# A change to a kernel

A Trainium2 kernel in raw Bass. Each change is traced through the code before it is run; then its result is given, and at the end why.

## The inputs

From the reference program:

~~~python
D_MODEL = 1024
BATCH = 1
SEQ = 512
DEPTH = 2
N_EVEN = (DEPTH + 1) // 2
N_ODD = DEPTH // 2
HGRN_HEADS = 4
HGRN_DK = 128
HGRN_DV = 128
HGRN_QK_WIDTH = HGRN_HEADS * HGRN_DK
HGRN_V_WIDTH = HGRN_HEADS * HGRN_DV
HGRN_CHUNK = 32
S5_WIDTH = D_MODEL // 2
S5_GROUP = 16
S5_GROUPS = S5_WIDTH // S5_GROUP
S5_STATE = 64
EVEN_PROJ = 2 * HGRN_QK_WIDTH + 2 * HGRN_V_WIDTH + S5_WIDTH
EVEN_MIX = HGRN_V_WIDTH + S5_WIDTH
GDN_HEADS = 8
GDN_DK = 128
GDN_DV = 128
GDN_QK = GDN_HEADS * GDN_DK
GDN_V = GDN_HEADS * GDN_DV
GDN_CONV = 4
GDN_CHUNK = 64
ODD_PROJ = 2 * GDN_QK + 2 * GDN_V + 2 * GDN_HEADS
PEER_HEADS = 8
PEER_NKEYS = 128
PEER_EXPERTS = PEER_NKEYS * PEER_NKEYS
PEER_DKEY = 256
PEER_DHALF = PEER_DKEY // 2
PEER_TOPK = 16
PEER_BLOCK = 128
RMS_EPS = 1e-6
L2_EPS = 1e-6
kernel_name = 'hybrid_hgrn2_s5_gdn_peer'
~~~

The reference program's inputs, by name, type and shape:

~~~text
x: float32 [1, 512, 1024]
norm_mix_w: float32 [2, 1024]
norm_ffn_w: float32 [2, 1024]
norm_out_w: float32 [1024]
ev_in_w: float32 [1, 1024, 2560]
ev_out_w: float32 [1, 1024, 1024]
hgrn_lb: float32 [2, 512]
hgrn_gn_w: float32 [1, 128]
s5_a_re: float32 [1, 32, 64]
s5_a_im: float32 [1, 32, 64]
s5_log_dt: float32 [1, 32]
s5_b_re: float32 [1, 32, 64, 16]
s5_b_im: float32 [1, 32, 64, 16]
s5_c_re: float32 [1, 32, 16, 64]
s5_c_im: float32 [1, 32, 16, 64]
s5_d: float32 [1, 32, 16]
s5_glu_w: float32 [1, 512, 512]
od_in_w: float32 [1, 1024, 4112]
od_out_w: float32 [1, 1024, 1024]
gdn_conv_w: float32 [1, 4, 3072]
gdn_a_log: float32 [1, 8]
gdn_dt_bias: float32 [1, 8]
gdn_gn_w: float32 [1, 128]
peer_wq: float32 [2, 1024, 2048]
peer_sub_keys: float32 [2, 2, 128, 128]
peer_u: float32 [2, 16384, 1024]
peer_v: float32 [2, 16384, 1024]
~~~

## The kernel

This version passes the check below. Parts that the changes do not touch are left out, as marked.

~~~python
import math
from contextlib import ExitStack
import concourse.bass as bass
from concourse import mybir
F32 = mybir.dt.float32
I32 = mybir.dt.int32
U32 = mybir.dt.uint32
ALU = mybir.AluOpType
ACT = mybir.ActivationFunctionType
AX = mybir.AxisListType
P = 128
D = 1024
T = 512
DC = D // P
TT = T // P
# ... lines 16 to 18 left out
ST = 16
GH = 8
PH = 8
NK = 128
# ... lines 23 to 32 left out
NS = 8
NS_LONG = 15
PAIRS = 4
HEADS = PH * TT
GT = 2 * P
ROUNDS = 2 * HEADS
ROUTE_SLOT = 9
# ... lines 40 to 52 left out
    def link(self, ins):
        self.k += 1
        ins.then_inc(self.sem, 1)
        self.eng.wait_ge(self.sem, self.base + self.k)
QUERY_AT = {1: (226, 242, 265, 270, 201, 210, 219, 235), 2: (482, 498, 521, 526, 477, 487, 492, 531)}
def query_at(gi, q):
# ... lines 59 to 65 stand in the diff
    return gi in QUERY_AT and q >= 4
def head_in_at(g, hd):
# ... lines 68 to 78 left out
def mixed_at(g):
    return state_at(g, ST) + 2
def first_at(m):
    return (264, 524)[m]
def spread(part):
    raw, at, by, rest, slots = SPREAD[part]
    def slot(t):
# ... lines 86 to 92 stand in the diff
    return back_at(m, p - 1) + 7 if p else first_at(m) + 11 + 6 * m
def z_at(m, c):
# ... lines 95 to 102 left out
    return 3 if p else 2.5
def out_at(gi):
# ... lines 105 to 111 stand in the diff
    _held = _uses.setdefault(slot_of(_i), [])
    SLOT_BEFORE[_i] = _held[-1] if _held else None
# ... lines 114 to 126 left out
def g_slot(g):
    return spread("even") if g else None
def weight_order():
    todo = []
# ... lines 131 to 142 left out
    for m in range(2):
        for p in range(4):
            for i in range(6):
                todo.append((spread(m)(front_at(m, p) + front_step(p) * i), 1, "m_mm", (4 * m + p) * 6 + i,
                             44 + 8 * (i // 2) + 2 * p + i % 2))
    todo.sort()
    return todo
WROUND = [int(x[0] // TOPK) for x in weight_order()]
# ... lines 151 to 157 stand in the diff
                todo += [(query_at(gi, q) + 1.5, "q", gi, q), (query_at(gi, q) + 4.5, "sc", gi, q)]
    for t in range(1, 2 * TT):
        todo += [(rows_at(t, i), "x", t, i) for i in range(8)]
    for t in range(2 * TT):
        todo += [(finish_at(t, i), "hy", t, i) for i in range(3)]
# ... lines 163 to 172 left out
class Paced:
    def __init__(self, start, steps, slot=None, first=0):
        self.start, self.steps, self.slot = start, steps, slot or (lambda t: t)
        self.due = self.slot(start + first)
    def upto(self, now):
        while self.due <= now:
            step = next(self.steps, None)
            self.due = math.inf if step is None else self.slot(self.start + step)
def trunk(nc, xT, wall, glu_w, s5_b, s5_bt, s5_c, small, uv_tab, out):
    ctx = ExitStack()
    with ctx:
# ... lines 184 to 192 left out
        mean_d = sb("mean_d", [P, P])
# ... lines 194 to 203 left out
        ps = [xps[i // 2][:, i % 2, :] for i in range(4)]
        ps += [ctx.enter_context(nc.psum_tensor(f"ps{i}", [P, T], F32)) for i in range(4, 8)]
        def region(at, *shape):
            n = 1
            for x in shape:
                n *= x
            assert at + n <= ARENA, (at, n)
            v = arena[:, at:at + n]
            if len(shape) == 2:
                return v.rearrange("p (a b) -> p a b", a=shape[0])
            if len(shape) == 3:
                return v.rearrange("p (a b c) -> p a b c", a=shape[0], b=shape[1])
            return v
# ... lines 217 to 219 left out
        norm_w = small_in("norm_w").rearrange("p (n k) -> p n k", k=DC)
# ... lines 221 to 224 left out
        eps_col = cols[:, 0:1]
        tab_c, tab_s = region(28160, ST, P), region(30208, ST, P)
        bw, baw = region(32256, 2, 4, P), region(33280, 2, 4, P)
        uT = region(34304, 4, GT)
        mixh = region(35328, HG, GT)
        turn_x, turn_y, turn_b = (region(36352 + GT * i, GT) for i in range(3))
        sg = region(36352, 4, GT)
# ... lines 232 to 235 left out
        bT, abT = region(18432, 2, 4, P), region(19456, 2, 4, P)
        tab_t = region(20480, 2, ST * 64)
        prod = [region(22528 + T * i, ST, 32) for i in range(4)]
        bmask = region(24576, P)
        place4 = region(42248, 4, 32)
# ... lines 241 to 247 stand in the diff
        turn_back = cols[:, 512:544].rearrange("p (s w) -> p s w", w=2)
        x_last = cols[:, 544:576].rearrange("p (s w) -> p s w", w=2)
# ... lines 250 to 286 left out
        sc = region(0, PH + 2, 2 * NK)
# ... lines 288 to 290 left out
        xn = region(7680, DC, GT)
# ... lines 292 to 302 left out
        hm = region(26112, DC, GT)
# ... lines 304 to 323 left out
        trt, nrt = rt[:, 0:GT], rt[:, GT:T]
# ... lines 325 to 331 left out
        def heads2(x):
            return x.rearrange("p (e t) -> p e t", e=2)
        def tiles4(x):
            return x.rearrange("p (j x) -> p j x", j=4)
        def tl(j):
            return slice(P * j, P * j + P)
        def own_tokens(gi):
            return slice(GT * (gi % 2), GT * (gi % 2) + GT)
# ... lines 340 to 378 left out
        arrived = [sem(f"arrived{i}") for i in range(NS_LONG)]
# ... lines 380 to 384 left out
        def _(sp):
            sp.dma_start(consts[:, :], small).then_inc(s["small_loaded"], 16)
            sp.dma_start(h[:, :, own_tokens(0)], xT[:, :, own_tokens(0)]).then_inc(x_loaded[0], 16)
# ... lines 388 to 397 left out
            sp.dma_start(h[:, :, own_tokens(1)], xT[:, :, own_tokens(1)]).then_inc(x_loaded[1], 16)
            sp.dma_start(glu_w2[0], glu_w).then_inc(s["glu_loaded"], 16)
# ... lines 400 to 414 left out
            for r in range(ROUNDS + 1):
# ... lines 416 to 426 left out
                if r == 7:
                    sp.wait_ge(s["e_mm"], 40)
                    sp.dma_start(glu_w2[1], glu_w).then_inc(s["glu_loaded"], 16)
# ... lines 430 to 441 left out
        def _(pool):
            own = Chain(pool, s["pool_own"])
# ... lines 444 to 459 left out
            def gather(g, k):
                at = g * TOPK + k
# ... lines 462 to 468 stand in the diff
                    pool.wait_ge(s["v_free"], SLOT_BEFORE[at] // 2 * 2 + 2)
                pool.indirect_dma_start(
# ... lines 471 to 473 left out
            for r in range(ROUNDS):
                if r == 14:
                    row = zT[:, 0, 0:P].bitcast(I32)
                    col = zT[:, 0, P:2 * P].bitcast(I32)
                    pool.wait_ge(s["xn_ready"], 2)
                    pool.iota(row, [[0, P]], base=0, channel_multiplier=1)
                    pool.iota(col, [[1, P]], base=0, channel_multiplier=0).then_inc(s["const_pool"], 1)
                for k in range(TOPK):
# ... lines 482 to 500 stand in the diff
                    pe.wait_ge(w_arrived[n % NSLOT], 16 * (n // NSLOT + 1))
                for k in range(4 * half, 4 * half + 4):
# ... lines 503 to 510 left out
            def query(gi, q, c):
                if c == 0:
                    side_free(("q", gi, q))
                    pe.wait_ge(s["xn_ready"], gi + 1)
                for half in range(2):
                    weights("q_mm", QUERY_N[gi, q] * 2 + c, half, side[:, GT * c:GT * c + GT],
                            [xn[:, k, :] for k in range(DC)])
            def scores(gi, q):
                side_free(("sc", gi, q))
                for j in range(4):
                    mm = pe.matmul(side[:, tl(j)], pq[:, j % 2, tl(j // 2)], keys[:, gi // 2, j % 2, :],
# ... lines 522 to 528 stand in the diff
                    if k % 4 == 3:
                        mm.then_inc(s["rows_mm"], 1)
# ... lines 531 to 535 left out
            def to_rows(t, i):
                side_free(("x", t, i))
                pe.wait_ge(s["xn_ready"], t // 2 + 1)
# ... lines 539 to 552 left out
                                   stop=True, skip_group_check=True)
                mm.then_inc(s["ids_mm"], 1)
            def values(g, b):
                at = g * TOPK + 2 * b
                pe.wait_ge(s["w_ready"], 8 * g + b + 1)
                if b == 0 and g and g % PH == 0:
                    pe.wait_ge(s["y_copied"], g // PH)
                for half in range(2):
                    for j in range(2):
                        c = (block_of(2 * b + j) + 2 * half) % 4
                        mm = pe.matmul(ps[4 + half][32 * c:32 * c + 32, :], wdiag[:, b % PAIRS, j, :],
                                       pair_row(at + j, 1)[:, T * half:T * half + T],
                                       start=(g % PH == 0 and b % 4 == 0), stop=False, skip_group_check=True)
# ... lines 566 to 610 left out
            def u_rows(g):
                for i in range(4):
                    yield proj_at(g, ("u", i)) - proj_at(g, ("u", 0))
                    if i == 0:
                        pe.wait_ge(s["hm_ready"], 2 * g + 1)
                    if g == 0 and i:
                        pe.wait_ge(s["u_ready"], i)
                    if g and i == 0:
                        pe.wait_ge(s["rows_done"], 10)
                    if g and i >= 2:
                        pe.wait_ge(s["u_ready"], 4 + i - 1)
                    proj(g, ("u", i), 0, u_bank(g, i))
                    yield proj_at(g, ("u", i)) - proj_at(g, ("u", 0)) + 1.5
                    if i == 0:
                        pe.wait_ge(s["hm_ready"], 2 * g + 2)
                    proj(g, ("u", i), 1, u_bank(g, i))
            def pair_weights():
                pe.wait_ge(s["ab_ready"], 1)
                for i in range(2):
                    for q in range(4):
                        mm = pe.transpose(ps[(2, 7)[i]][:, tl(q)], abT[:, i, q, :], ident[:, :])
                    mm.then_inc(s["ab_tr"], 1)
                for q in range(4):
                    for i in range(2):
                        mm = pe.matmul(ps[3][:, tl(q)], bT[:, i, q, :],
                                       cw[:, i, 4 * q:4 * q + 4, :].rearrange("p a b -> p (a b)"),
                                       start=(q + i == 0), stop=(i == 1), skip_group_check=True)
                mm.then_inc(s["k0_mm"], 1)
                yield 0
# ... lines 640 to 698 left out
            def head_in(g, hd):
                n = 4 * g + hd
                b0, b1 = head_banks(g, hd)
                for j in range(4):
                    yield 3 * j
                    if j == 0 and g == 0 and hd >= 2:
                        pe.wait_ge(s["mixh_ready"], n - 1)
                    if j == 0 and g:
                        if hd:
                            pe.wait_ge(s["mixh_ready"], n)
                        else:
                            pe.wait_ge(s["u_ready"], 8)
# ... lines 711 to 756 left out
            def first_rows(t, part, chunks):
                banks = ((ps[6], ps[1]), (ps[2], ps[4]))[t]
                for c in chunks:
                    if part[0] == 0:
                        pe.wait_ge(s["first_w"], 16 * (4 if c < 4 else DC))
                    for k in part:
                        mm = pe.matmul(banks[c // 4][:, tl(c % 4)], first_w[c][:, k, :], mix[0][k][:, tl(t)],
                                       start=(c % 4 == 0 and k == 0), stop=(k == DC - 1), skip_group_check=True)
# ... lines 765 to 783 stand in the diff
            def first_scores(hd):
                side_free(("sc", 0, -1 - hd))
                for j in range(2):
# ... lines 787 to 792 stand in the diff
                for hd in range(2):
                    for c in range(2):
                        if hd + c:
                            yield 0.5 * (2 * hd + c)
                        n, at = WSLOT["q_mm", 2 * hd + c], GT * c + P * hd
                        for k in range(DC):
                            mm = pe.matmul(side[:, at:at + P], wring[:, n % NSLOT, k, :], xn[:, k, tl(1)],
                                           start=(k == 0), stop=(k == DC - 1), skip_group_check=True)
                        mm.then_inc(s["q_mm"], 1)
                yield 3
                side_free(("sc", 0, 0))
                for j in range(4):
                    mm = pe.matmul(side[:, tl(j)], pq[:, j % 2, tl(j // 2)], keys[:, 0, j % 2, :], start=(j == 0),
                                   stop=(j == 3), skip_group_check=True)
                mm.then_inc(s["side_mm"], 1)
            def rows_ahead():
                pe.wait_ge(s["u_ready"], 4)
                pe.wait_ge(s["mixh_ready"], 2)
                first_rows(0, (0, 1), range(4))
                yield 6
                pe.wait_ge(s["mixh_ready"], 3)
                first_rows(0, (2,), range(4))
                first_rows(0, (0, 1), range(4, DC))
# ... lines 816 to 845 stand in the diff
                for n in range(4):
                    o = ps[2 + n // 2][:, GT * (n % 2):GT * (n % 2) + GT]
                    for k in range(4):
                        mm = pe.matmul(o, glu_w2[1][:, k, P * n:P * n + P], uT[:, k, :], start=(k == 0), stop=(k == 3),
                                       skip_group_check=True)
                    if n % 2:
                        mm.then_inc(s["s5_glu"], 1)
                        if n == 1:
                            yield 1
            def gates_in(m):
                yield 10.5
                pe.wait_ge(s["tile_normed"], m + 1)
                if m:
                    pe.wait_ge(s["xn_ready"], 3)
# ... lines 860 to 1044 left out
            def out_rows(gi):
                z = out_step(gi)
                if gi >= 2:
# ... lines 1048 to 1054 stand in the diff
                    if c % 2 == 0 and c >= 4:
                        pe.wait_ge(s["out_added"], 4 * gi + c // 2 - 1)
# ... lines 1057 to 1059 left out
                for i in range(4):
                    yield 8 * z + 1 + i
                    pe.wait_ge(s["hsq_ready"], 4 * gi + i + 1)
                    for e in range(2):
                        mm = pe.matmul(ps[2][:, 0:GT], mean_d[:, :], hsq[gi - 1][i][:, GT * e:GT * e + GT],
# ... lines 1065 to 1075 stand in the diff
            paced += [Paced(back_at(m, p), back(m, p), spread(m)) for m in range(2) for p in range(4)]
            paced += [Paced(front_at(m, p), front(m, p), spread(m)) for m in range(2) for p in range(4)]
            paced += [Paced(out_at(gi), out_rows(gi), out_slot(gi)) for gi in range(1, 4)]
            for x in range(-360, 0):
# ... lines 1080 to 1103 stand in the diff
            for r in range(ROUNDS + 1):
                for x in range(2 * TOPK):
# ... lines 1106 to 1127 left out
        def _(act):
            own = Chain(act, s["act_own"])
            def squares(g):
                act.wait_ge(x_loaded[g], 16)
                for i in range(2):
                    act.activation((halves, halves1)[g][:, 4 * i:4 * i + 4, :], h[:, 4 * i:4 * i + 4, own_tokens(g)],
                                   ACT.Square).then_inc(s["sq_ready"], 1)
# ... lines 1135 to 1148 stand in the diff
            act.wait_ge(s["masks_built"], 1)
            squares(0)
            act.wait_ge(s["s5_theta"], 2)
            act.activation(cols[:, 32:48], cols[:, 32:48], ACT.Exp).then_inc(s["s5_trig_exp"], 1)
            act.activation(cols[:, 4:12], cols[:, 4:12], ACT.Exp).then_inc(s["s5_trig_exp"], 1)
# ... lines 1154 to 1158 left out
            def mark(ins):
                own.k += 1
                ins.then_inc(own.sem, 1)
            def settled():
                act.wait_ge(own.sem, own.base + own.k)
# ... lines 1164 to 1166 left out
            def scores(gi, q):
                act.wait_ge(s["side_mm"], SIDE_MM["sc", gi, q])
                if kept_apart(gi, q):
                    act.wait_ge(s["ids_ready"], 2 * PH * gi - PH + q + 1)
                elif q > 1:
                    act.wait_ge(s["ids_ready"], 2 * PH * gi + q - 1)
                elif gi:
                    act.wait_ge(s["ids_ready"], 2 * PH * (gi - 1) + PH + q + 1)
# ... lines 1175 to 1184 left out
            def to_rows(t, i):
                act.wait_ge(s["side_mm"], SIDE_MM["x", t, i])
                act.wait_ge(s["dot_done"], PH * TOPK * t - TOPK + 8 * (i // 4) + 7 + i // 2 % 2)
                act.activation(xrep[:, i // 2, T * (i % 2):T * (i % 2) + T], side[:, :],
                               ACT.Copy).then_inc(s["side_done"], 1)
            def soft(g):
                act.wait_ge(s["soft_in"], g + 1)
                act.activation(soft_e, sel_v, ACT.Exp, bias=soft_m, accum_out=soft_s).then_inc(s["soft_exp"], 1)
            def gelus(g, b):
# ... lines 1194 to 1203 left out
                for n in two:
                    m = act.activation(wdiag[:, b % PAIRS, n % 2, :], wdiag[:, b % PAIRS, n % 2, :], ACT.Copy,
                                       scale=gate[g % 2][:, n:n + 1])
                m.then_inc(s["w_ready"], 1)
            def y_rows(t):
                act.wait_ge(s["v_free"], (t + 1) * PH * TOPK)
# ... lines 1210 to 1216 left out
            def finish_last(i):
# ... lines 1218 to 1224 left out
                else:
                    act.wait_ge(s["tile_normed"], TT)
                    root = trt[:, tl(t % 2)]
                    own.link(act.activation(root, ps[1][:, 0:P], ACT.Ln, bias=eps_col))
                    act.activation(root, root, ACT.Exp, scale=-0.5).then_inc(s["tile_root"], 1)
            def finish(t, i):
# ... lines 1231 to 1238 left out
                else:
# ... lines 1240 to 1242 left out
                    root = trt[:, tl(t % 2)]
                    act.activation(root, side[:, 0:P], ACT.Ln, bias=eps_col).then_inc(s["side_done"], 1)
                    act.wait_ge(s["side_done"], SIDE["hy", t, i] + 1)
                    act.activation(root, root, ACT.Exp, scale=-0.5).then_inc(s["tile_root"], 1)
            def decay_rate():
                act.activation(na, small_in("ab")[:, 0:GH], ACT.Exp).then_inc(s["s5_trig_exp"], 1)
            def u_rows(g):
                for i in range(4):
                    yield proj_at(g, ("u", i)) - proj_at(g, ("u", 0)) + 3
                    act.wait_ge(s["e_mm"], PROJ_N[g, ("u", i)] + 1)
                    act.activation(uT[:, i, :], u_bank(g, i), ACT.Copy).then_inc(s["u_ready"], 1)
            def pair_weights():
                for i in range(2):
                    act.wait_ge(s["ab_tr"], i + 1)
                    act.activation(baw[:, i], ps[(2, 7)[i]][:, :].rearrange("p (q t) -> p q t", q=4),
                                   ACT.Copy).then_inc(s["baw_ready"], 1)
                yield 0
            def head_in(g, hd):
# ... lines 1261 to 1264 left out
                act.wait_ge(s["e_mm"], PROJ_N[g, (hd, 0)] + 1)
                act.activation(head_kd(g, hd), b0[:, lo], ACT.Sigmoid).then_inc(s["hg_f"], 1)
# ... lines 1267 to 1269 left out
                act.activation(head_key(g, hd), head_kd(g, hd), ACT.Identity, scale=noml[:, hd:hd + 1],
                               bias=oml[:, hd:hd + 1])
                act.activation(head_cum(g, hd), head_kd(g, hd), ACT.Ln, scale=oml[:, hd:hd + 1],
                               bias=lbv[:, hd:hd + 1]).then_inc(s["hg_ln"], 1)
                yield 6.5
                act.wait_ge(s["e_mm"], PROJ_N[g, (hd, 1)] + 1)
                act.activation(head_q(g, hd), b1[:, lo], ACT.Silu).then_inc(s["hg_q"], 1)
                yield 9.5
                act.wait_ge(s["e_mm"], PROJ_N[g, (hd, 2)] + 1)
                act.activation(head_v(g, hd), b0[:, lo], ACT.Copy).then_inc(s["hg_v"], 1)
                yield 12.5
                act.wait_ge(s["e_mm"], PROJ_N[g, (hd, 3)] + 1)
                act.activation(head_gate(g, hd), b1[:, lo], ACT.Silu).then_inc(s["hg_g"], 1)
            def head(g, hd):
# ... lines 1284 to 1290 left out
                act.activation(head_ke(g, hd), cum, ACT.Exp, scale=-1.0).then_inc(s["hg_exp"], 1)
                act.activation(kd, kd, ACT.Exp)
                act.activation(totH[:, hd, :], cum.rearrange("p (c l) -> p c l", l=HC)[:, :, HC - 1],
                               ACT.Exp).then_inc(s["hg_exp"], 1)
# ... lines 1295 to 1303 left out
                root = head_ke(g, hd)
                own.link(act.activation(root, b1[:, lo], ACT.Ln, bias=eps_col))
                act.activation(root, root, ACT.Exp, scale=-0.5).then_inc(s["hg_root"], 1)
            def first_glu():
                act.wait_ge(s["s5_ysum"], 3)
                act.activation(uT[:, 0:3, :], uT[:, 0:3, :], ACT.Gelu).then_inc(s["s5_gelu"], 1)
# ... lines 1310 to 1328 stand in the diff
                act.wait_ge(s["q_first"], hd + 1)
                act.activation(pq[:, :, 0:P], side[:, :].rearrange("p (c t) -> p c t", c=2)[:, :, 0:P],
                               ACT.Copy).then_inc(s["side_done"], 1)
            def first_scores(hd):
                act.wait_ge(s["side_mm"], SIDE_MM["sc", 0, -1 - hd])
                act.activation(sc[:, hd, :], side[:, 0:GT], ACT.Copy).then_inc(s["side_done"], 1)
            def two_heads():
                act.wait_ge(s["q_mm"], 4)
                act.activation(pq, side[:, :].rearrange("p (c t) -> p c t", c=2), ACT.Copy).then_inc(s["side_done"], 1)
                yield 1.5
                act.wait_ge(s["side_mm"], SIDE_MM["sc", 0, 0])
                act.activation(sc[:, 2:4, :], side[:, :].rearrange("p (g k) -> p g k", g=2),
                               ACT.Copy).then_inc(s["side_done"], 1)
            def glu(g):
                act.wait_ge(s["s5_ysum"], 8)
                act.activation(uT, uT, ACT.Gelu).then_inc(s["s5_gelu"], 1)
                for i in range(2):
                    yield 2.5 + i
                    act.wait_ge(s["s5_glu"], 2 * g + i + 1)
                    act.activation(sg[:, 2 * i:2 * i + 2, :], heads2(ps[2 + i][:, :]),
                                   ACT.Sigmoid).then_inc(s["s5_sig"], 1)
            def gates_in(m):
                yield 14.5
                act.wait_ge(s["ba_mm"], m + 1)
                act.activation(beta_c, ps[2][:, 0:32].rearrange("p (t x) -> p t x", t=2)[:, :, 0:GH],
                               ACT.Sigmoid).then_inc(s["beta_ready"], 1)
# ... lines 1355 to 1357 left out
                act.activation(gt1, gt1, ACT.Ln, bias=ones[:, 0:1]).then_inc(s["a_ln"], 1)
# ... lines 1359 to 1363 left out
                act.activation(kbe_c, both[:, 0], ACT.Exp).then_inc(s["cols_exp"], 1)
                yield 20.5
                act.wait_ge(s["scale_cols"], m + 1)
                act.activation(tail_c, tail_c, ACT.Exp).then_inc(s["tail_exp"], 1)
            def front(m, p):
                n, step = 4 * m + p, front_step(p)
                for i in range(3):
# ... lines 1371 to 1383 left out
                    for e in range(2):
                        mm = act.activation(heads2(conv[i])[:, e, :], src[:, e, :], ACT.Copy,
                                            scale=conv_w[:, GH * i + 2 * p + e, 3:4])
# ... lines 1387 to 1398 left out
                    act.activation(raw[i][:, 0:T], raw[i][:, 0:T], ACT.Exp, scale=-0.5).then_inc(s["l2_root"], 1)
            def z_in(m):
                for i in range(4):
# ... lines 1402 to 1410 left out
                    act.activation(dst, heads2(ps[z_banks(m)[i]][:, :]), ACT.Silu).then_inc(s["z_done"], 1)
            def back(m, p):
# ... lines 1413 to 1419 left out
                act.activation(qdT, ps[1][:, :], ACT.Exp).then_inc(s["gq_exp"], 1)
# ... lines 1421 to 1423 left out
                for j in range(4):
                    mm = act.activation(lmT[:, tl(j)], ps[1][:, tl(j)], ACT.Relu, scale=-1.0,
                                        bias=dec_c[:, j % 2, hd[j]:hd[j] + 1])
                own.link(mm)
                act.activation(lmT, lmT, ACT.Exp, scale=-1.0).then_inc(s["lm_exp"], 1)
# ... lines 1429 to 1435 left out
                for j in range(4):
                    mm = act.activation(ktail[:, tl(j)], ps[1][:, tl(j)], ACT.Copy,
                                        scale=tail_c[:, j % 2, hd[j]:hd[j] + 1])
# ... lines 1439 to 1441 left out
                for j in range(4):
                    mm = act.activation(vb[:, tl(j)], ps[0][:, tl(j)], ACT.Copy,
                                        scale=beta_c[:, j % 2, hd[j]:hd[j] + 1])
# ... lines 1445 to 1464 left out
                act.activation(kbT, ps[3][:, :], ACT.Copy, scale=-1.0).then_inc(s["kc_ready"], 1)
                for t in range(2):
# ... lines 1467 to 1469 left out
                    act.activation(vnew, heads2(ps[2][:, 0:GT]), ACT.Copy).then_inc(s["vn_ready"], 1)
# ... lines 1471 to 1477 left out
                act.activation(xs, xs, ACT.Exp, scale=-0.5).then_inc(s["g_root"], 1)
            def out_rows(gi):
                z = out_step(gi)
                for i in range(4):
                    yield 2 * z * i + z + 3
                    act.wait_ge(s["out_added"], 4 * gi + i + 1)
                    act.activation(heads2(hsq[gi - 1][i]), h[:, 2 * i:2 * i + 2, own_tokens(gi)],
                                   ACT.Square).then_inc(s["hsq_ready"], 1)
                yield 8 * z + 5.5
                act.preload_act_table_set(ROOT_SET)
                act.wait_ge(s["hsum"], gi + 2)
# ... lines 1489 to 1498 stand in the diff
            paced += [Paced(front_at(m, p), front(m, p), spread(m)) for m in range(2) for p in range(4)]
            paced += [Paced(out_at(gi), out_rows(gi), out_slot(gi)) for gi in range(1, 4)]
# ... lines 1501 to 1507 stand in the diff
                first_tokens(i)
            soft(0)
            first_query(1)
# ... lines 1511 to 1517 stand in the diff
            for r in range(ROUNDS + 1):
                done = r // PH - 1 if r % PH == 0 and r else None
# ... lines 1520 to 1543 left out
        def _(dve):
            own = Chain(dve, s["dve_own"])
# ... lines 1546 to 1562 left out
            def norm_apply(n, root, src, dst, ks):
                for k in ks:
                    m = stt(dst[:, k, :], src[:, k, :], norm_w[:, n, k:k + 1], root, ALU.mult, ALU.mult)
                return m
# ... lines 1567 to 1604 left out
            def mixer_in(g):
                dve.wait_ge(s["root_ready"], g + 1)
# ... lines 1607 to 1613 stand in the diff
                    pc, psn = cols[:, 96 + 32 * m:112 + 32 * m], cols[:, 112 + 32 * m:128 + 32 * m]
# ... lines 1615 to 1695 left out
            def states(g):
# ... lines 1697 to 1700 left out
                for st in range(ST):
# ... lines 1702 to 1716 left out
                    tt(zy, bu, sin, ALU.mult).then_inc(s["s5_xy"], 1)
                    yield at + 0.5
                    dve.wait_ge(s["s5_xy"], n + 1)
# ... lines 1720 to 1735 left out
                    if g and st >= 2:
                        dve.wait_ge(s["s5_y"], ST + st // 2 * 2)
# ... lines 1738 to 1752 left out
            def head(g, hd):
# ... lines 1754 to 1793 left out
                mark(stt(key, b0[:, 0:GT], gn_col[:, 0:1], ke, ALU.mult, ALU.mult))
                settled()
# ... lines 1796 to 1820 stand in the diff
            def settled():
                dve.wait_ge(own.sem, own.base + own.k)
            def route(g):
                keyed = score_rows(g // PH, g % PH).rearrange("p (c k) -> p c k", c=2)
                dve.wait_ge(s["side_done"], SIDE["sc", g // (2 * PH), {0: -1, 1: -2, PH: 0, PH + 1: 0}.get(g, g % PH)] + 1)
# ... lines 1826 to 1913 left out
            def tile_done(t):
                yield 10
                dve.wait_ge(s["tile_root"], t + 1)
                if t < TT:
                    m, n, root, src, dst = t // 2, 2, trt, h[:, :, own_tokens(t // 2)], hm
                    if m:
                        dve.wait_ge(s["z_mm"], 8)
                else:
                    n, root, src, dst = 4, trt[:, tl(t % 2)], h[:, :, tl(t % TT)], ysq
# ... lines 1923 to 2011 left out
            def back(m, p):
# ... lines 2013 to 2051 left out
                if m:
# ... lines 2053 to 2055 left out
                    tt(z, heads2(xs), z, ALU.mult).then_inc(s["mix1_ready"], 1)
# ... lines 2057 to 2059 left out
            def z_in(m):
                for i in range(4):
# ... lines 2062 to 2065 left out
                    tt(z, z, heads2(z_gate[i % 2]), ALU.mult).then_inc(s["mix1_ready"], 1)
            def out_rows(gi):
                z = out_step(gi)
                for i in range(4):
# ... lines 2070 to 2072 left out
                    tt(x, x, heads2(ps[i % 2][:, :]), ALU.add).then_inc(s["out_added"], 1)
                yield 8 * z + 6.5
                dve.wait_ge(s["h_root"], gi + 2)
                dve.wait_ge(s["out_added"], 4 * gi + 4)
# ... lines 2077 to 2081 left out
                mm.then_inc(s["xn_ready"], 1)
# ... lines 2083 to 2089 left out
            paced = [Paced(state_at(g, 0), states(g), g_slot(g)) for g in range(2)]
# ... lines 2091 to 2096 left out
            paced += [Paced(z_at(m, 0), z_in(m), spread(m)) for m in range(1)]
            paced += [Paced(back_at(m, p), back(m, p), spread(m)) for m in range(2) for p in range(4)]
            paced += [Paced(front_at(m, p), front(m, p), spread(m)) for m in range(2) for p in range(4)]
            paced += [Paced(out_at(gi), out_rows(gi), out_slot(gi)) for gi in range(1, 4)]
# ... lines 2101 to 2112 stand in the diff
            for r in range(ROUNDS + 1):
# ... lines 2114 to 2130 stand in the diff
                    for part in paced:
                        part.upto(TOPK * r + k + 0.5)
# ... lines 2133 to 2189 left out
~~~

## The check

Each version is built for the chip and then run in the instruction-level simulator with its race detector on. The run must end, and the outputs must be finite and agree with the reference within bounds. A version can fail by a data race, a semaphore race, a deadlock, NaN or inf, wrong values, a read of memory that it has not written, or a refusal by the build. The simulator fills memory that was never written with NaN and refuses most reads of bytes that still belong to an earlier tile.

## Change 1, to the kernel above

~~~diff
--- before.py
+++ after.py
@@ -59,7 +59,7 @@
     if gi in QUERY_AT:
         return QUERY_AT[gi][q]
     r = (-2, 14, 30, 46)[gi] + q
-    return 16 * r + (8 if r == 0 else 9 if r % 8 == 0 and r > 0 else 2)
+    return 16 * r + (12 if r == 0 else 9 if r % 8 == 0 and r > 0 else 2)
 QUERIES = sorted(((gi, q) for gi in range(4) for q in range(PH)), key=lambda x: query_at(*x))
 QUERY_N = {x: n for n, x in enumerate(QUERIES)}
 def kept_apart(gi, q):
@@ -86,7 +86,7 @@
         now = at + (t - raw) * by
         return now if now < rest else now + slots
     return slot
-SPREAD = {"even": (1, 8, 1.05, math.inf, 0), 0: (264, 264, 1.02, 380, 8), 1: (524, 524, 1.03, 637, 8)}
+SPREAD = {"even": (1, 11, 1.04, math.inf, 0), 0: (264, 264, 1.02, 380, 8), 1: (524, 524, 1.03, 637, 8)}
 def back_at(m, p):
     return first_at(m) + 32 + 6 * m + 34 * p
 def front_at(m, p):
@@ -105,7 +105,7 @@
     return (0, 126, z_at(0, DC) + 2, back_at(1, 3) + 34)[gi]
 LONG_FROM = 47 * TOPK
 def slot_of(at):
-    return at % NS if at < LONG_FROM else (at - LONG_FROM) % NS_LONG
+    return (at + 2) % NS if at < LONG_FROM else (at - LONG_FROM + 2) % NS_LONG
 SLOT_BEFORE, SLOT_USE = {}, {}
 _uses = {}
 for _i in range(ROUNDS * TOPK):
@@ -151,7 +151,7 @@
 WEIGHTS = [x[2:] for x in weight_order()]
 WSLOT = {(x[0], x[1]): n for n, x in enumerate(WEIGHTS)}
 def side_order():
-    todo = [(-10, "q", 0, -1), (-9, "sc", 0, -1), (-8, "q", 0, -2), (-7, "sc", 0, -2), (4.5, "q", 0, 0), (6.7, "sc", 0, 0)]
+    todo = [(-10, "q", 0, -1), (-9, "sc", 0, -1), (-8, "q", 0, -2), (-7, "sc", 0, -2), (8.5, "q", 0, 0), (10.7, "sc", 0, 0)]
     for gi in range(4):
         for q in range(PH):
             if gi or q > 1:
@@ -241,7 +241,7 @@
         glu_w2 = [region(13824, 4, T), region(26112, 4, T)]
         hstate = scr[:, 3, :].rearrange("p (a b) -> p a b", a=HG)
         halves = scr[:, :, :].rearrange("p a (b t) -> p (a b) t", b=2)
-        halves1 = region(0, DC, GT)
+        halves1 = region(26112, DC, GT)
         first_w = [region(9728 + 1024 * c if c < 4 else 17920 + 1024 * c, DC, P) for c in range(DC)]
         first_sq2 = [region(40200 + 1024 * t, DC, P) for t in range(2)]
         turn_pair = cols[:, 480:512].rearrange("p (s w) -> p s w", w=2)
@@ -462,7 +462,9 @@
                 if k == 0:
                     pool.wait_ge(s["ids_ready"], g + 1)
                     if g == 0:
-                        pool.wait_ge(s["first_mm"], 4)
+                        pool.wait_ge(s["first_mm"], 2)
+                if g == 0 and k in (4, 6):
+                    pool.wait_ge(s["first_mm"], 1 + k // 2)
                 if at == LONG_FROM:
                     pool.wait_ge(s["xn_ready"], 4)
                 if SLOT_BEFORE[at] is not None:
@@ -482,19 +484,16 @@
                     gather(r, k)
         @block.tensor
         def _(pe):
-            def norm_sum(g):
-                for k in range(DC):
+            def norm_sum(g, ks):
+                for k in ks:
                     if k % 4 == 0:
                         pe.wait_ge(s["sq_ready"], 2 * g + k // 4 + 1)
-                    mm = pe.matmul(ps[(2, 6)[g]][:, 0:GT], mean_d[:, :], (halves, halves1)[g][:, k, :], start=(k == 0),
+                    mm = pe.matmul(ps[(2, 0)[g]][:, 0:GT], mean_d[:, :], (halves, halves1)[g][:, k, :], start=(k == 0),
                                    stop=(k == DC - 1))
-                mm.then_inc(s["sum_ready"], 1)
+                if k == DC - 1:
+                    mm.then_inc(s["sum_ready"], 1)
             pe.wait_ge(s["const_pool"], 1)
-            norm_sum(0)
-            def second_norm():
-                pe.wait_ge(s["u_ready"], 4)
-                norm_sum(1)
-                yield 0
+            norm_sum(0, range(DC))
             def weights(stream, count, half, o, rhs, first=True):
                 n = WSLOT[stream, count]
                 if half == 0:
@@ -522,7 +521,8 @@
                                    start=(j == 0), stop=(j == 3), skip_group_check=True)
                 mm.then_inc(s["side_mm"], 1)
             def first_tokens():
-                pe.wait_ge(s["xn_first"], 1)
+                pe.wait_ge(s["xn_first"], 2)
+                pe.wait_ge(s["root_ready"], 2)
                 for k in range(DC):
                     mm = pe.matmul(ps[k // 4][:, tl(k % 4)], xn[:, k, tl(0)], ident[:, :], start=True, stop=True,
                                    skip_group_check=True)
@@ -765,19 +765,21 @@
                     if k == DC - 1 and c % 4 == 3:
                         mm.then_inc(s["first_mm"], 1)
             def first_sum(t):
-                for k in range(DC):
-                    if k % 4 == 0:
-                        pe.wait_ge(s["hsq_ready"], 2 * t + k // 4 + 1)
-                    mm = pe.matmul(ps[(3, 5)[t]][:, 0:P], mean_d[:, :], first_sq2[t][:, k, :], start=(k == 0),
-                                   stop=(k == DC - 1))
+                for n in range(DC):
+                    k = n if t == 0 else (n + 4) % DC
+                    if n % 4 == 0:
+                        pe.wait_ge(s["hsq_ready"], 2 * t + n // 4 + 1)
+                    mm = pe.matmul(ps[(3, 5)[t]][:, 0:P], mean_d[:, :], first_sq2[t][:, k, :], start=(n == 0),
+                                   stop=(n == DC - 1))
                 mm.then_inc(s["hsum"], 1)
             def first_query(hd):
                 side_free(("q", 0, -1 - hd))
-                pe.wait_ge(s["xn_first"], 1)
                 for c in range(2):
                     n = WSLOT["q_mm", 2 * hd + c]
                     pe.wait_ge(w_arrived[n % NSLOT], 16 * (n // NSLOT + 1))
                     for k in range(DC):
+                        if k % 4 == 0 and c == 0:
+                            pe.wait_ge(s["xn_first"], k // 4 + 1)
                         mm = pe.matmul(side[:, GT * c:GT * c + P], wring[:, n % NSLOT, k, :], xn[:, k, tl(0)],
                                        start=(k == 0), stop=(k == DC - 1), skip_group_check=True)
                 mm.then_inc(s["q_first"], 1)
@@ -787,6 +789,9 @@
                     mm = pe.matmul(side[:, tl(j)], pq[:, j, 0:P], keys[:, 0, j, :], start=(j == 0), stop=(j == 1),
                                    skip_group_check=True)
                 mm.then_inc(s["side_mm"], 1)
+            def tile_one_sum():
+                first_sum(1)
+                yield 0
             def two_heads():
                 side_free(("q", 0, 0))
                 pe.wait_ge(s["xn_ready"], 1)
@@ -816,30 +821,25 @@
                 yield 14
                 first_rows(0, (2,), range(4, DC))
             def first_glu():
-                def part(ks, n):
-                    o = ps[(0, 5)[n // 2]][:, GT * (n % 2):GT * (n % 2) + GT]
+                def part(ks, t):
                     for k in ks:
-                        mm = pe.matmul(o, glu_w2[0][:, k, P * n:P * n + P], uT[:, k, :], start=(n % 2 + k == 0),
-                                       stop=(k == 3), skip_group_check=True)
+                        for n in range(4):
+                            mm = pe.matmul(ps[(0, 5)[t]][:, tl(n)], glu_w2[0][:, k, P * n:P * n + P], uT[:, k, tl(t)],
+                                           start=(n + k == 0), stop=(k == 3), skip_group_check=True)
                     return mm
                 pe.wait_ge(s["s5_gelu"], 1)
                 pe.wait_ge(s["glu_loaded"], 16)
-                pe.wait_ge(s["root_ready"], 2)
-                for n in (0, 1):
-                    part(range(3), n)
+                part(range(3), 0)
                 yield 1.5
                 pe.wait_ge(s["hg_root"], 4)
-                for n in (2, 3):
-                    part(range(3), n)
+                part(range(3), 1)
                 yield 5
                 pe.wait_ge(s["mixh_ready"], 4)
                 first_rows(0, (3,), range(DC))
                 yield 11.5
                 pe.wait_ge(s["s5_gelu"], 2)
-                for n in range(4):
-                    mm = part((3,), n)
-                    if n % 2:
-                        mm.then_inc(s["s5_glu"], 1)
+                for t in range(2):
+                    part((3,), t).then_inc(s["s5_glu"], 1)
             def glu(g):
                 pe.wait_ge(s["s5_gelu"], 3)
                 pe.wait_ge(s["glu_loaded"], 32)
@@ -1048,7 +1048,7 @@
                     pe.wait_ge(s["mix1_ready"], 8 + 4 * (gi - 2))
                 else:
                     pe.wait_ge(s["mixh_ready"], 8)
-                    pe.wait_ge(s["mixu_ready"], 3)
+                    pe.wait_ge(s["mixu_ready"], 5)
                 for c in range(DC):
                     if c:
                         yield z * c
@@ -1065,11 +1065,11 @@
                                        start=(i + e == 0), stop=(i + e == 4), skip_group_check=True)
                 mm.then_inc(s["hsum"], 1)
             paced = [Paced(proj_at(g, ("u", 0)), u_rows(g), g_slot(g)) for g in range(2)]
-            paced += [Paced(-147.5, pair_weights()), Paced(-104, second_norm())]
+            paced += [Paced(-147.5, pair_weights())]
             paced += [Paced(state_at(g, 0) - 2.5, states(g), g_slot(g)) for g in range(2)]
             paced += [Paced(head_in_at(g, hd), head_in(g, hd), g_slot(g)) for g in range(2) for hd in range(HG)]
             paced += [Paced(head_at(g, hd), head(g, hd), g_slot(g)) for g in range(2) for hd in range(HG)]
-            paced += [Paced(-80, first_glu()), Paced(mixed_at(1) + 1, glu(1), g_slot(1)), Paced(3.25, two_heads())]
+            paced += [Paced(-80, first_glu()), Paced(mixed_at(1) + 1, glu(1), g_slot(1)), Paced(4.5, tile_one_sum()), Paced(7.25, two_heads())]
             paced += [Paced(-95, rows_ahead())]
             paced += [Paced(first_at(m), gates_in(m), spread(m)) for m in range(2)]
             paced += [Paced(z_at(m, 0), z_in(m), spread(m)) for m in range(2)]
@@ -1080,24 +1080,29 @@
                 for part in paced:
                     part.upto(x / 2)
             low, high = range(4), range(4, DC)
-            pe.wait_ge(s["s5_xy"], ST)
-            first_rows(1, low, range(3))
             pe.wait_ge(s["mixu_ready"], 2)
             first_rows(0, high, range(DC))
-            first_rows(1, low, range(3, 6))
+            pe.wait_ge(s["s5_sig"], 2)
+            norm_sum(1, low)
             first_sum(0)
-            first_rows(1, low, range(6, DC))
-            first_rows(1, high, range(2))
+            norm_sum(1, high)
             first_query(0)
             first_scores(0)
             first_tokens()
-            first_rows(1, high, range(2, DC))
+            pe.wait_ge(s["s5_xy"], ST)
+            first_rows(1, low, high)
             first_query(1)
             across(0)
             first_scores(1)
+            pe.wait_ge(s["mixu_ready"], 4)
             for i in range(8):
                 first_tile_rows(i)
-            first_sum(1)
+                if i < 4:
+                    first_rows(1, high, (4 + i,))
+                elif i < 6:
+                    first_rows(1, low, range(2 * i - 8, 2 * i - 6))
+                else:
+                    first_rows(1, high, range(2 * i - 12, 2 * i - 10))
             queries = {query_at(gi, q): (gi, q) for gi in range(4) for q in range(PH) if gi or q > 1}
             rows = {rows_at(t, i): (t, i) for t in range(1, 2 * TT) for i in range(8)}
             finishes = {finish_at(t, i): (t, i) for t in range(2 * TT) for i in range(3)}
@@ -1135,14 +1140,12 @@
             def norm_root(g):
                 act.preload_act_table_set(ROOT_SET)
                 act.wait_ge(s["sum_ready"], g + 1)
-                root = (trt, nrt)[g]
-                own.link(act.activation(root, ps[(2, 6)[g]][:, 0:GT], ACT.Ln, bias=eps_col))
-                act.activation(root, root, ACT.Exp, scale=-0.5).then_inc(s["root_ready"], 1)
-            def second_norm():
-                act.wait_ge(s["mixh_ready"], 1)
+                own.link(act.activation(trt, ps[(2, 0)[g]][:, 0:GT], ACT.Ln, bias=eps_col))
+                act.activation(trt, trt, ACT.Exp, scale=-0.5).then_inc(s["root_ready"], 1)
+            def second_squares():
+                act.wait_ge(s["e_mm"], 20)
                 squares(1)
-                yield 12
-                norm_root(1)
+                yield 0
             act.wait_ge(s["small_loaded"], 16)
             act.activation(cols[:, 16:32], small_in("s5_ldt"), ACT.Exp).then_inc(s["s5_trig_exp"], 1)
             act.wait_ge(s["const_pool"], 1)
@@ -1310,19 +1313,21 @@
                 yield 12.5
                 act.wait_ge(s["s5_ysum"], 4)
                 act.activation(uT[:, 3, :], uT[:, 3, :], ACT.Gelu).then_inc(s["s5_gelu"], 1)
-                for i in range(2):
-                    yield 14 + i
-                    act.wait_ge(s["s5_glu"], i + 1)
-                    act.activation(sg[:, 2 * i:2 * i + 2, :], heads2(ps[(0, 5)[i]][:, :]),
-                                   ACT.Sigmoid).then_inc(s["s5_sig"], 1)
+                for t in range(2):
+                    for i in range(2):
+                        yield 14 + 2 * t + i
+                        act.wait_ge(s["s5_glu"], t + 1)
+                        act.activation(sg[:, 2 * i:2 * i + 2, tl(t)], tiles4(ps[(0, 5)[t]][:, :])[:, 2 * i:2 * i + 2, :],
+                                       ACT.Sigmoid).then_inc(s["s5_sig"], 1)
             def first_norm(t):
-                for i in range(2):
-                    act.wait_ge(s["out_added"], 2 * t + i + 1)
+                for n in range(2):
+                    i = (n, 1 - n)[t]
+                    act.wait_ge(s["out_added"], 2 * t + n + 1)
                     act.activation(first_sq2[t][:, 4 * i:4 * i + 4, :], h[:, 4 * i:4 * i + 4, tl(t)],
                                    ACT.Square).then_inc(s["hsq_ready"], 1)
+                yield 1.5
                 act.preload_act_table_set(ROOT_SET)
                 act.wait_ge(s["hsum"], t + 1)
-                act.wait_ge(s["hm_ready"], 4)
                 own.link(act.activation(nrt[:, tl(t)], ps[(3, 5)[t]][:, 0:P], ACT.Ln, bias=eps_col))
                 act.activation(nrt[:, tl(t)], nrt[:, tl(t)], ACT.Exp, scale=-0.5).then_inc(s["h_root"], 1)
             def first_query(hd):
@@ -1489,10 +1494,10 @@
                 own.link(act.activation(nrt, ps[2][:, 0:GT], ACT.Ln, bias=eps_col))
                 act.activation(nrt, nrt, ACT.Exp, scale=-0.5).then_inc(s["h_root"], 1)
             paced = [Paced(proj_at(g, ("u", 0)), u_rows(g), g_slot(g)) for g in range(2)]
-            paced += [Paced(-147, pair_weights()), Paced(-112, second_norm())]
+            paced += [Paced(-147, pair_weights()), Paced(-83, second_squares())]
             paced += [Paced(head_in_at(g, hd), head_in(g, hd), g_slot(g)) for g in range(2) for hd in range(HG)]
             paced += [Paced(head_at(g, hd), head(g, hd), g_slot(g), 0 if g or hd else -18) for g in range(2) for hd in range(HG)]
-            paced += [Paced(-81.5, first_glu()), Paced(mixed_at(1), glu(1), g_slot(1)), Paced(5.25, two_heads())]
+            paced += [Paced(-81.5, first_glu()), Paced(mixed_at(1), glu(1), g_slot(1)), Paced(4, first_norm(1)), Paced(9.25, two_heads())]
             paced += [Paced(first_at(m), gates_in(m), spread(m)) for m in range(2)]
             paced += [Paced(z_at(m, 0), z_in(m), spread(m)) for m in range(2)]
             paced += [Paced(back_at(m, p), back(m, p), spread(m)) for m in range(2) for p in range(4)]
@@ -1501,7 +1506,9 @@
             for x in range(-360, 0):
                 for part in paced:
                     part.upto(x / 2)
-            first_norm(0)
+            for _ in first_norm(0):
+                pass
+            norm_root(1)
             first_query(0)
             first_scores(0)
             for i in range(2):
@@ -1511,7 +1518,6 @@
             first_scores(1)
             for i in range(8):
                 first_tile_rows(i)
-            first_norm(1)
             queries = {query_at(gi, q): (gi, q) for gi in range(4) for q in range(PH) if gi or q > 1}
             rows = {rows_at(t, i): (t, i) for t in range(1, 2 * TT) for i in range(8)}
             finishes = {finish_at(t, i): (t, i) for t in range(2 * TT) for i in range(3)}
@@ -1607,7 +1613,7 @@
                 if g:
                     dve.wait_ge(s["e_mm"], 20)
                 for i in range(2):
-                    norm_apply(0, (trt, nrt)[g], h[:, :, own_tokens(g)], hm,
+                    norm_apply(0, trt, h[:, :, own_tokens(g)], hm,
                                range(4 * i, 4 * i + 4)).then_inc(s["hm_ready"], 1)
             for m in range(8):
                 if m:
@@ -1796,25 +1802,41 @@
                 tt(mixh[:, hd, :], key, head_gate(g, hd), ALU.mult).then_inc(s["mixh_ready"], 1)
             def glu(g):
                 yield 4
+                if g:
+                    dve.wait_ge(s["s5_sig"], 6)
+                    for i in range(2):
+                        x = uT[:, 2 * i:2 * i + 2, :]
+                        mm = tt(x, x, sg[:, 2 * i:2 * i + 2, :], ALU.mult)
+                    mm.then_inc(s["mixu_ready"], 1)
+                else:
+                    first_gate(0)
+            def first_gate(t):
                 for i in range(2):
-                    dve.wait_ge(s["s5_sig"], 2 * g + (2 if g else i + 1))
-                    x = uT[:, 2 * i:2 * i + 2, :]
-                    mm = tt(x, x, sg[:, 2 * i:2 * i + 2, :], ALU.mult)
-                    if i or g == 0:
-                        mm.then_inc(s["mixu_ready"], 1)
-                if g == 0:
-                    mixer_in(1)
+                    dve.wait_ge(s["s5_sig"], 2 * t + i + 1)
+                    x = uT[:, 2 * i:2 * i + 2, tl(t)]
+                    tt(x, x, sg[:, 2 * i:2 * i + 2, tl(t)], ALU.mult).then_inc(s["mixu_ready"], 1)
             def first_added(t):
                 banks = ((ps[6], ps[1]), (ps[2], ps[4]))[t]
-                for i in range(2):
-                    dve.wait_ge(s["first_mm"], 2 * t + i + 1)
+                for n in range(2):
+                    i = (n, 1 - n)[t]
+                    dve.wait_ge(s["first_mm"], 2 * t + n + 1)
                     x = h[:, 4 * i:4 * i + 4, tl(t)]
                     tt(x, x, tiles4(banks[i][:, :]), ALU.add).then_inc(s["out_added"], 1)
+            def first_weighted(i):
+                dve.wait_ge(s["out_added"], i + 1)
+                mark(tt(xn[:, 4 * i:4 * i + 4, tl(0)], h[:, 4 * i:4 * i + 4, tl(0)],
+                        norm_w[:, 1, 4 * i:4 * i + 4].unsqueeze(2).to_broadcast([P, 4, P]), ALU.mult))
+            def first_scaled():
+                settled()
+                dve.wait_ge(s["h_root"], 1)
+                for i in range(2):
+                    x = xn[:, 4 * i:4 * i + 4, tl(0)]
+                    tt(x, x, nrt[:, tl(0)].unsqueeze(1).to_broadcast([P, 4, P]), ALU.mult).then_inc(s["xn_first"], 1)
             def first_apply(t):
                 dve.wait_ge(s["h_root"], t + 1)
                 dve.wait_ge(s["out_added"], 2 * t + 2)
                 norm_apply(1, nrt[:, tl(t)], h[:, :, tl(t)], xn[:, :, tl(t)],
-                           range(DC)).then_inc(s[("xn_first", "xn_ready")[t]], 1)
+                           range(DC)).then_inc(s["xn_ready"], 1)
             def mark(ins):
                 own.k += 1
                 ins.then_inc(own.sem, 1)
@@ -2101,12 +2123,15 @@
             for x in range(-360, 0):
                 for part in paced:
                     part.upto(x / 2)
+            first_gate(1)
             first_added(0)
-            first_apply(0)
+            for i in range(2):
+                first_weighted(i)
+            first_scaled()
+            mixer_in(1)
             for _ in route(0):
                 pass
             across(0)
-            first_added(1)
             nxt = route(1)
             for _ in range(6):
                 next(nxt)
@@ -2114,17 +2139,23 @@
                 for k in range(TOPK):
                     if r < ROUNDS:
                         dot(r, k)
-                    if r == 0 and k == 1:
+                    if r == 0 and k == 3:
+                        first_added(1)
+                    if r == 0 and k == 5:
                         first_apply(1)
                     for part in paced:
                         part.upto(TOPK * r + k)
                     if k == 5:
                         for _ in nxt:
                             pass
-                    if k == (14 if r % PH == 0 else ROUTE_SLOT):
+                    if r and k == (14 if r % PH == 0 else ROUTE_SLOT):
                         nxt = route(r + 2) if r + 2 < ROUNDS else iter(())
+                    if r == 1 and k == 2:
+                        nxt = route(2)
                     next(nxt, None)
-                    if k % 2 == 0:
+                    if k % 2 == 0 or r == 1 and k < 5:
+                        next(nxt, None)
+                    if r == 1 and k < 5:
                         next(nxt, None)
                     if r + 1 < ROUNDS and k == 7:
                         across(r + 1)
~~~

### Trace

1. Hunks in order.
- `query_at` at r 0: 8 becomes 12.
- `SPREAD["even"]`: start 11, rate 1.04.
- `slot_of`: shifted by 2.
- `side_order`: the two-head entries move to 8.5 and 10.7.
- `halves1`: 0 becomes 26112.
- Pool: `first_mm` waits split into 2, 3, 4.
- `norm_sum`: takes `ks`; bank ps[6] becomes ps[0].
- `first_tokens`: waits `xn_first` 2 and `root_ready` 2.
- `first_sum(1)`: rotated, now inside the loop at 4.5. `first_query` waits per half.
- `first_glu`: split by token tile over ps[0] and ps[5].
- `out_rows`: `mixu_ready` 5.
- PE prologue reordered.
- ACT: `norm_root` uses `trt`; `second_squares`; four sigmoids; `first_norm(1)` paced.
- DVE: `first_gate`, `first_weighted`, `first_scaled`, moved `mixer_in(1)`, `first_added(1)` at k=3, `first_apply(1)` at k=5, `route(2)` at r=1.

2. Do early gathers overwrite `first_w`? `first_w` holds 9728..13824 for c 0..3 and 22016..26112 for c 4..7. The ring's base is left out; the two ranges fit eight slots of 2048 words from 9728 to 26112. On that reading, k=0..3 take slots 2..5 (13824..22016). These hold, among others, `glu_w2[0]` and set-up tables, which PE has passed when `first_mm` is 2.

3. Is increment 3 really chunks 4..7? For tile 1, `first_rows(1, low, high)` does their k 0..3. Then i=0..3 run c=4,5,6,7 with high k, and c=7 increments: 3. i=4,5 run low k of c 0,1 then 2,3; i=6,7 run high k, and c=3 increments: 4. The order matches the pool waits.

4. DVE `first_added(1)`: n=0 takes i=1, bank ps[4], wait 3; n=1 takes i=0, ps[2], wait 4. ACT squares i=1 on `out_added` 3. `first_sum(1)` starts at k=4 on `hsq_ready` 3. All three rotations agree.

5. Ring seam. at=752 gives slot 2; the previous slot 2 holder satisfies (at+2)%8=2, so 744, wait 746. at=757 gives slot 7, holder 749, wait 750. at=758 is slot 8, no holder, after `xn_ready` 4. at=765 is slot 0, holder 750, wait 752. `SLOT_BEFORE` is rebuilt from the same function, so the seam closes.

6. `halves1` now equals `hm` (26112..28160). ACT writes after `e_mm` 20, when all 20 first-half projections have read hm. `mixer_in(1)` overwrites after `e_mm` 20 and `root_ready` 2; that root needs `sum_ready` 2, after PE's last read. `glu_w2[1]` arrives only after `e_mm` 40. No overlap.

7. ps[0]. Tile 0's glu product is read by two sigmoids, `s5_sig` 1 and 2. PE waits `s5_sig` 2 before `norm_sum(1, low)`. ACT then reads ps[0] in `norm_root(1)`, and `first_tokens` waits `root_ready` 2. Its ps[1] half was read by `first_added(0)`, before `xn_first` 2. Closed.

8. `first_glu` lost `root_ready` 2. Was it ps[0]'s guard? The first product waits `s5_gelu` 1, an ACT increment behind the earlier ACT head reads if those are emitted before -81.5; `head_in_at` is left out. ps[5] keeps `hg_root` 4. Flags: `start=(n+k==0)` is the first matmul in each bank and clears the bank's bits. The other three tiles overwrite at k=0 and add after. By the Trainium skill's PSUM page, one first-flag per bank with disjoint columns is sound.

9. `trt` reuse: `mixer_in(0)` read it before `hm_ready` 2, hence before `e_mm` 20 and `sum_ready` 2. `mixer_in(1)` no longer reads nrt, so dropping ACT's `hm_ready` 4 is consistent.

10. `first_weighted` writes `xn` after `out_added`; `settled()` waits for both marks before `first_scaled` reads them, covering the same-engine hazard the vector page warns of. Operands are SBUF broadcasts of step 0. `first_query` c=0 waits 1 then 2; c=1 follows.

11. `mixu_ready`: two from tile 0, two from tile 1, one from g=1, total 5. PE waits 2, 4, 5. `s5_sig`: 4, then 6 for g=1. `s5_glu` reaches 2 before g=1, so `2 * g + i + 1` still fits.

12. Is there a cycle at loop entry? DVE runs dots 0..3, needing gathers under `first_mm` 2 and token rows. PE produces 3 and 4 while issuing those rows, and of DVE it waits there only for `mixu_ready` 4, given by `first_gate(1)` before the loop. DVE then waits `first_mm` 3, 4; gather 4 needs only 3. At k=5 DVE waits `h_root` 2: PE 4.5, ACT 4 and 5.5 supply it without a printed wait on dot 6. No cycle shows.

13. ps[5] and ps[4] against `values(0, 0)`. Could that matmul, needing only `w_ready` 1 after dots 0 and 1, come before DVE's ps[4] read or ACT's ps[5] Ln? Its place in the PE loop and ACT's gelu slots are left out. If ACT's first gelu follows the 5.5 step, `w_ready` 1 orders both, because that Ln needs `out_added` 4. This stays the main open risk.

14. Side bank order: two heads at PE 7.25 and 10.25, ACT 9.25 and 10.75, then query (0,2) at 12 and scores at 16.5. `side_order` has 8.5, 10.7, 13.5, 16.5: the same order. `route(2)` begins at slot 18, after the scores, and is drained at r=1, k=5; `route(3)` starts at k=9. `route(1)` is drained at r=0, k=5. No route is dropped.

15. Even spread: a raw offset of 100 moves from 113 to 115. `out_rows(1)` keeps its raw time of 126, and `glu(1)` must be emitted before it. The raw `mixed_at(1)` depends on lines left out; the shift there is about two slots.

16. No printed line yields a fault. The riskiest new access is the norm sum in ps[0], closed by `pe.wait_ge(s["s5_sig"], 2)` and by `root_ready` 2 in `first_tokens`. What remains open is the spacing of ps[4] and ps[5] against `values`, which would be a data race, and a schedule stall from the later even spread. The forecast is a pass with moderate confidence.

Verdict before the run: it passes the check (chance of passing: 66 in 100).

### Result

The version failed with a data race.

~~~text
PsumBankConflict: PSUM bank conflict (core 0): PE WRITE(ps4) and the earlier DVE READ(ps4) both use PSUM bank 4, partitions 0-31, and nothing orders them: the earlier instruction is DVE instruction #522 and engine PE is only synchronized with DVE instructions through #514.
Prior Instruction I-19518 : DVE TensorTensor wait:S[first_mm]>=3 out=[dt.float32@h_set+2176:[[4096, 128], [512, 4], [1, 128]]] in=[dt.float32@h_set+2176:[[4096, 128], [512, 4], [1, 128]], dt.float32@ps4_set:[[512, 128], [1, 512]]] op=AluOpType.add  update:S[out_added]++1
Current Instruction I-5419 :  PE Matmult wait:S[w_ready]>=1 out=[dt.float32@ps4_set:[[512, 32], [1, 512]]] in=[dt.float32@arena_set+14848:[[42888, 128], [1, 512]], dt.float32@scr_set:[[2048, 128], [1, 32]]] start_tensor_calc=True stop_tensor_calc=False tile_size=(128, 32) tile_position=(0, 0) 
~~~

## Trying a fix

Step 13 named this race: `values(0, 0)` writes ps4 on `w_ready` 1 while DVE #522 reads it. PE knows DVE only through #514, so `first_sum(1)`, whose `hsq_ready` waits cover #522, comes later. A repair must issue that sum first and hold `values(0, 0)` for `h_root` 2, covering ps5.

~~~diff
--- before.py
+++ after.py
@@ -555,4 +555,6 @@
             def values(g, b):
                 at = g * TOPK + 2 * b
+                if g == 0 and b == 0:
+                    pe.wait_ge(s["h_root"], 2)
                 pe.wait_ge(s["w_ready"], 8 * g + b + 1)
                 if b == 0 and g and g % PH == 0:
@@ -790,7 +792,4 @@
                                    skip_group_check=True)
                 mm.then_inc(s["side_mm"], 1)
-            def tile_one_sum():
-                first_sum(1)
-                yield 0
             def two_heads():
                 side_free(("q", 0, 0))
@@ -1070,5 +1069,5 @@
             paced += [Paced(head_in_at(g, hd), head_in(g, hd), g_slot(g)) for g in range(2) for hd in range(HG)]
             paced += [Paced(head_at(g, hd), head(g, hd), g_slot(g)) for g in range(2) for hd in range(HG)]
-            paced += [Paced(-80, first_glu()), Paced(mixed_at(1) + 1, glu(1), g_slot(1)), Paced(4.5, tile_one_sum()), Paced(7.25, two_heads())]
+            paced += [Paced(-80, first_glu()), Paced(mixed_at(1) + 1, glu(1), g_slot(1)), Paced(7.25, two_heads())]
             paced += [Paced(-95, rows_ahead())]
             paced += [Paced(first_at(m), gates_in(m), spread(m)) for m in range(2)]
@@ -1104,4 +1103,5 @@
                 else:
                     first_rows(1, high, range(2 * i - 12, 2 * i - 10))
+            first_sum(1)
             queries = {query_at(gi, q): (gi, q) for gi in range(4) for q in range(PH) if gi or q > 1}
             rows = {rows_at(t, i): (t, i) for t in range(1, 2 * TT) for i in range(8)}
~~~

`h_root` 2 follows both `out_added` increments and the Ln that reads ps[5], so `values(0, 0)` finds both banks free. DVE dots 0 to 3 and `first_added(1)` need only PE work issued before `first_sum(1)`, so no cycle shows. The risk is a left-out ACT step before slot 5.5 that waits for PE's loop, or a second race in the moved even blocks that this one hid. Chance of passing: 68 in 100.

The patched version passed the check.

The run confirms that the one added wait and the moved sum together end the race in the simulator; the patched version was not run on a chip. It does not prove the move of `first_sum(1)` alone. The try's "must" is too strong for the reported pair: the `hsq_ready` waits of the moved sum already stand behind both reads of `first_added(1)`, and a wait for `out_added` 3 in `values(0, 0)` would also order the ps4 read. The wait for `h_root` 2 matters for ACT's Ln on ps5. The patch cures the fault. It gives up the sum's slot at 4.5: PE now waits in `first_sum(1)` before its main loop. That no left-out ACT step would block was a guess, which the run bears out.

## Why change 1 failed

The deciding rule is in the Trainium skill's PSUM page: a TensorE write and a VectorE read of one bank and quadrant need ordering. Before the change, `first_added(1)` preceded every dot and `first_sum(1)` preceded PE's main loop. The change put the ps4 read behind dot 3, and the message shows that `w_ready` 1, the wait of `values(0, 0)`, does not cover it. On a chip an overlap raises `PSUM_COLLISION` with wrong data, and an early `start` write would destroy the tile-1 sums not yet read in the partitions that it writes. Harm depends on timing.

The trace in hindsight. Step 13 asked the right question and rightly left it as the main open risk. Its way out was "If ACT's first gelu follows the 5.5 step, `w_ready` 1 orders both". Nothing printed supported that condition, and the message shows that `w_ready` 1 does not order the ps4 read. The old placement before the loop had been the protection, and no step listed it as lost.

Step 13 also treated ps[5] as an ordering matter between Ln and the values. It did not ask what `first_sum(1)` at 4.5 does to a bank in which `values` half 1 may already be accumulating: its `start` would overwrite columns 0:128 and clear the bank's bits. The patched version issues that sum before the loop. Step 16's "No printed line yields a fault" and its forecast of a pass were false: the `first_added(1)` call at k = 3 and the `w_ready` wait in `values` are both printed, and they are the two sides of the race. It also called the already closed ps[0] access the riskiest, above the one that it left open.

Step 2's reading of the ring is borne out: the message's operand offset 14848 is 13824 + 1024, the second half of slot 2.

To carry over. When a PSUM read moves from before a loop into it, check that the bank's next writer, or an instruction before it on its engine, waits on a semaphore that this read, or something ordered after it, raises. When a reduction with `start` moves likewise, check that no open accumulation group already uses its bank in the same quadrants.
